# A change to a kernel

A Trainium2 kernel in Tile for eight cores. Each change is traced through the code before it is run; then its result is given, and at the end why.

## The inputs

From the reference program:

~~~python
D_MODEL = 1024
BATCH = 1
SEQ = 512
DEPTH = 1
MIX_WIDTH = D_MODEL
ATT_WIDTH = MIX_WIDTH // 2
ATT_HEAD_DIM = 64
ATT_HEADS = ATT_WIDTH // ATT_HEAD_DIM
ROT_DIM = ATT_HEAD_DIM // 4
ROPE_THETA = 500000.0
MOBA_BLOCK = 256
MOBA_TOPK = 3
Q_CHUNK = 128
MLSTM_WIDTH = MIX_WIDTH - ATT_WIDTH
MLSTM_HEADS = 4
MLSTM_HEAD_DIM = MLSTM_WIDTH // MLSTM_HEADS
MLSTM_CHUNK = 64
CONV_WIDTH = 4
NORM_EPS = 1e-6
IN_SPLITS = (ATT_WIDTH,) * 4 + (MLSTM_WIDTH,) * 5 + (MLSTM_HEADS,) * 2
kernel_name = 'hybrid_moba_mlstm_block'
_drawn_inputs = setup_float32
def setup_float32(seed: int = 0) -> dict:
    key = jax.random.key(0)
    ks = jax.random.split(key, 12)
    f32 = jnp.float32
    nrm = lambda k, shape: jax.random.normal(k, shape, f32)
    in_cols = sum(IN_SPLITS)
    return {
        'x': nrm(ks[0], (BATCH, SEQ, D_MODEL)),
        'pre_norm_g': 1.0 + 0.05 * nrm(ks[1], (DEPTH, D_MODEL)),
        'w_in': nrm(ks[2], (DEPTH, D_MODEL, in_cols)) * D_MODEL ** -0.5,
        'mlstm_i_bias': 0.1 * nrm(ks[3], (DEPTH, MLSTM_HEADS)),
        'mlstm_f_bias': jnp.linspace(3.0, 6.0, MLSTM_HEADS, dtype=f32)[None, :] + 0.01 * nrm(ks[4], (DEPTH, MLSTM_HEADS)),
        'conv_w': nrm(ks[5], (DEPTH, CONV_WIDTH, 2 * MLSTM_WIDTH)) * CONV_WIDTH ** -0.5,
        'conv_b': 0.01 * nrm(ks[6], (DEPTH, 2 * MLSTM_WIDTH)),
        'attn_out_g': 1.0 + 0.05 * nrm(ks[7], (DEPTH, ATT_WIDTH)),
        'mlstm_out_g': 1.0 + 0.05 * nrm(ks[8], (DEPTH, MLSTM_WIDTH)),
        'w_out': nrm(ks[9], (DEPTH, MIX_WIDTH, D_MODEL)) * MIX_WIDTH ** -0.5,
        'post_norm_g': 1.0 + 0.05 * nrm(ks[10], (DEPTH, D_MODEL)),
    }
def setup_float32(seed=0):
    import zlib
    import numpy as np
    out = dict(_drawn_inputs(seed))
    spreads = {}
    factors = {'mlstm_i_bias': 200.0, 'conv_b': 8.0, 'mlstm_out_g': 12.237, 'attn_out_g': 3.435}
    for name, (base, spread) in spreads.items():
        noise = np.random.default_rng([zlib.crc32(name.encode()), seed]).standard_normal(out[name].shape)
        drawn = base * np.exp(spread * noise) if base else spread * noise
        out[name] = jnp.asarray(drawn.astype(out[name].dtype))
    for name, factor in factors.items():
        out[name] = (out[name] * factor).astype(out[name].dtype)
    return out
def setup_inputs():
    return {k: jnp.asarray(v).astype(jnp.bfloat16) for k, v in setup_float32(0).items()}
~~~

## The kernel

This version passes the check below. Lines that stand in the diff are not repeated here, as marked.

~~~python
import numpy as np
import concourse.bass as bass
from concourse import mybir
F32 = mybir.dt.float32
BF = mybir.dt.bfloat16
A = mybir.AluOpType
AF = mybir.ActivationFunctionType
X = mybir.AxisListType.X
EPS = 1e-6
BIG = 1e30
def input_shard_spec():
    return {}
def _rope_tables():
    import ml_dtypes
    half = 8
    inv = np.power(np.float32(500000.0), -np.arange(half, dtype=np.float32) * np.float32(2.0 / 16))
    ang = np.arange(512, dtype=np.float32)[:, None] * inv[None, :]
    cos, sin = np.cos(ang).T, np.sin(ang).T
    c = np.ones((128, 512), np.float32)
    s = np.zeros((128, 512), np.float32)
    r = np.zeros((128, 128), np.float32)
    for h in range(2):
        o = 64 * h
        c[o : o + 8] = cos
        c[o + 8 : o + 16] = cos
        s[o : o + 8] = sin
        s[o + 8 : o + 16] = sin
        for i in range(8):
            r[o + 8 + i, o + i] = -1.0
# ... lines 30 to 35 stand in the diff
    w_out = ins["w_out"][0]
    out = outs[0][0]
    g = nc.gpsimd
    V = nc.vector
    S = nc.scalar
    T = nc.tensor
    from contextlib import ExitStack
    with ExitStack() as es:
        P = es.enter_context(tc.sbuf_pool(name="main", bufs=1))
        PS = es.enter_context(tc.psum_pool(name="psum", bufs=1))
        def sb(shape, dt, name):
            return P.tile(shape, dt, name=name)
        def bank(i, shape, dt=F32):
            return PS.tile(shape, dt, name=f"b{i}")
        xt = sb([128, 4, 1024], BF, "xt")
        xv = x.rearrange("(t p) d -> p t d", p=128)
        wt = sb([128, 8, 642], BF, "wt")
        wv = w_in.rearrange("(k p) c -> p k c", p=128)
        rope = sb([128, 1152], BF, "rope")
        ropeD = nc.inline_tensor(_rope_tables(), name="rope_tab")
        wo = sb([128, 8, 1024], BF, "wo")
        prg = sb([8, 128], BF, "prg")
        prm = sb([12, 128], BF, "prm")
        pbias = sb([128, 2], BF, "pbias")
        pfg = sb([128, 8], F32, "pfg")
        pf = sb([128, 12], F32, "pf")
        gB = sb([128, 512], BF, "gB")
        xres = sb([128, 512], BF, "xres")
# ... lines 64 to 69 stand in the diff
        epst = sb([128, 1], F32, "epst")
        tmp1 = sb([128, 1], F32, "tmp1")
        V.memset(onet[:], 1.0)
        V.memset(epst[:], EPS)
# ... lines 74 to 90 stand in the diff
        ldw(1, 1)
        ldw(0, 0)
# ... lines 93 to 124 stand in the diff
        lnv = sb([128, 4], F32, "lnv")
        rstd = sb([128, 4], F32, "rstd")
# ... lines 127 to 166 stand in the diff
        def attn_arm():
            with tc.sbuf_pool(name="attn", bufs=1) as ap:
# ... lines 169 to 242 stand in the diff
                U = N([128, 128], F32, "U")
# ... lines 244 to 288 stand in the diff
                    T.matmul(sm[:, d:4], onesf[:], sp[:, 0 : 4 - d], start=False, stop=d == 3)
# ... lines 290 to 329 stand in the diff
                    n = 512 - 128 * j
                    sps = sbk[1][:, 384:512] if j == 3 else sbk[j][:, 0:n]
                    T.matmul(sps, kS[:, j * 128 : j * 128 + 128], qS[:, j * 128 : 512], start=True, stop=True)
# ... lines 333 to 357 stand in the diff
                for b in range(2):
                    S.activation(den[:, 2 * b : 2 * b + 2].unsqueeze(2), nps[b][:, :, 128:129], AF.Abs)
                    S.activation(nj[:], nps[b][:, 0, 0:128], AF.Square, scale=128.0 ** -0.5, accum_out=mv[:, 2 * b, 1:2])
# ... lines 361 to 372 stand in the diff
                    src = nps[t // 2][:, t % 2, 0:128]
                    if t % 2 == 0:
                        S.activation(hm[:, t, :], src, AF.Copy, scale=c[:, t : t + 1])
# ... lines 376 to 381 stand in the diff
                        tps[:, 256 * b : 256 * b + 256].rearrange("p (d t) -> p d t", d=4),
                        gh[:, 0:1],
                        G[:, 256 * b : 256 * b + 256].rearrange("p (d t) -> p d t", d=4),
# ... lines 385 to 427 stand in the diff
        mine = sb([128, 512], BF, "mine")
        V.scalar_tensor_tensor(mine[:], yg[:], rb2[:, 0:1], xres[:], A.mult, A.add)
        every = sb([128, 8, 512], BF, "every")
        with tc.collective(replica_groups=[list(range(8))], shared_outs=[every[:]], sems=1) as cc:
            (rsem,) = cc.sems
            cc.remote_dma_broadcast_einops(every[:], mine[:], remote_sem=rsem, repeat="R p f -> S p R f")
            cc.wait_inc(rsem, 16, acquire=[every[:]])
        ov = out.rearrange("(r t) (h c) -> h t r c", r=8, h=2)
        for h in range(2):
            nc.sync.dma_start(out=ov[h], in_=every[64 * h : 64 * h + 64, :, :])
~~~

## The check

Each version is built for the chip and then run in the instruction-level simulator with its race detector on. The run must end, and the outputs must be finite and agree with the reference within bounds. A version can fail by a data race, a semaphore race, a deadlock, NaN or inf, wrong values, a read of memory that it has not written, or a refusal by the build. The simulator fills memory that was never written with NaN and refuses most reads of bytes that still belong to an earlier tile. Tile gives a tile its slot at its first write; tiles of one tag take their slots in the order in which the code first writes them, while other ready work may be reordered; a deadlock over slots is found when the kernel is built. The race detector takes semaphore waits and drains, with what follows from them, as order. Queue order serves between TensorE's matmuls and transposes, except in the row-tile case below; on another engine it does not order a compute instruction's write after an earlier compute instruction's read, whatever the distance. It also counts as data races, when nothing orders them, two engines on one PSUM bank and 32-partition quadrant, reads included; two matmuls from different row tiles of one tiling mode into one bank and quadrant; and two Pool instructions in which different Q7 cores both read or both write the same 16 partitions, the cores being counted from each operand's start partition. A wait on an engine's compute instruction covers its earlier compute instructions. Most reads of SBUF or PSUM bytes last written under another tensor's name are refused, padding included.

## Change 1, to the kernel above

~~~diff
--- before.py
+++ after.py
@@ -30,6 +30,9 @@
             r[o + i, o + 8 + i] = 1.0
     return np.concatenate([c, s, r], axis=1).astype(ml_dtypes.bfloat16)
 def kernel(tc, ins, outs):
+    with tc.manual_schedule():
+        _body(tc, ins, outs)
+def _body(tc, ins, outs):
     nc = tc.nc
     x = ins["x"][0]
     w_in = ins["w_in"][0]
@@ -64,6 +67,8 @@
         nc.sync.dma_start(out=xt[:, 0, :], in_=xv[:, 0, :])
         nc.sync.dma_start(out=xt[:, 1, :], in_=xv[:, 1, :])
         nc.sync.dma_start(out=prg[:], in_=ins["pre_norm_g"][0].rearrange("(k p) -> k p", p=128))
+        for t in range(2, 4):
+            nc.sync.dma_start(out=xt[:, t, :], in_=xv[:, t, :])
         warm = sb([128, 512], BF, "warm")
         V.memset(warm[:], 0.0)
         onet = sb([128, 1], F32, "onet")
@@ -74,17 +79,17 @@
         S.activation(tmp1[:], onet[:], AF.Sqrt)
         idf = sb([128, 128], F32, "idf")
         idb = sb([128, 128], BF, "idb")
+        onesf = sb([128, 128], F32, "onesf")
         g.memset(idf[:], 0.0)
         g.affine_select(out=idf[:], in_=idf[:], compare_op=A.not_equal, fill=1.0, base=0, pattern=[[-1, 128]], channel_multiplier=1)
-        g.tensor_copy(idb[:], idf[:])
+        V.tensor_copy(idb[:], idf[:])
+        g.memset(onesf[:], 1.0)
         pid = nc.partition_id()
         j4 = pid % 4
         base = pid * 128 + (pid // 4) * 1536
         def ldw(gi, pos):
             nc.sync.dma_start(out=wt[:, :, pos * 128 : pos * 128 + 128], in_=wv[:, :, bass.ds(base + 512 * gi, 128)])
         ldw(2, 4)
-        for t in range(2, 4):
-            nc.sync.dma_start(out=xt[:, t, :], in_=xv[:, t, :])
         with nc.allow_non_contiguous_dma(reason="gate columns"):
             nc.sync.dma_start(out=wt[:, :, 640:641], in_=wv[:, :, bass.ds(4608 + j4, 1)])
             nc.sync.dma_start(out=wt[:, :, 641:642], in_=wv[:, :, bass.ds(4612 + j4, 1)])
@@ -93,32 +98,28 @@
         ldw(3, 2)
         nc.sync.dma_start(out=rope[:], in_=ropeD[:, :])
         ldw(4, 3)
-        row = lambda ap: ap.rearrange("(o p) -> o p", o=1)
-        g.dma_start(out=prm[0:1, :], in_=row(ins["attn_out_g"][0, bass.ds(j4 * 128, 128)]))
-        g.dma_start(out=prm[1:2, :], in_=row(ins["mlstm_out_g"][0, bass.ds(j4 * 128, 128)]))
-        cw = ins["conv_w"][0]
-        g.dma_start(out=prm[2:6, :], in_=cw[:, bass.ds(j4 * 128, 128)])
-        g.dma_start(out=prm[6:7, :], in_=row(ins["conv_b"][0, bass.ds(j4 * 128, 128)]))
-        g.dma_start(out=prm[7:11, :], in_=cw[:, bass.ds(j4 * 128 + 512, 128)])
-        g.dma_start(out=prm[11:12, :], in_=row(ins["conv_b"][0, bass.ds(j4 * 128 + 512, 128)]))
+        row = lambda ap, n: ap.rearrange("(o p) -> o p", o=n)
+        c4 = bass.ds(j4 * 128, 128)
+        cw = ins["conv_w"][0].rearrange("j (w c) -> (j w) c", w=2)
+        g.dma_start(out=prm[2:10, :], in_=cw[:, c4])
+        g.dma_start(out=prm[10:12, :], in_=row(ins["conv_b"][0], 2)[:, c4])
         with nc.allow_non_contiguous_dma(reason="small params"):
             g.dma_start(out=pbias[:, 0:1], in_=ins["mlstm_i_bias"][0, bass.ds(j4, 1)].partition_broadcast(128))
             g.dma_start(out=pbias[:, 1:2], in_=ins["mlstm_f_bias"][0, bass.ds(j4, 1)].partition_broadcast(128))
+        g.dma_start(out=prm[0:1, :], in_=row(ins["attn_out_g"][0, c4], 1))
+        g.dma_start(out=prm[1:2, :], in_=row(ins["mlstm_out_g"][0, c4], 1))
         wov = w_out.rearrange("(k p) c -> p k c", p=128)
         for q in range(4):
             nc.sync.dma_start(out=wo[:, 2 * q : 2 * q + 2, :], in_=wov[:, 2 * q : 2 * q + 2, :])
         for h in range(2):
             nc.sync.dma_start(out=gB[64 * h : 64 * h + 64, :], in_=ins["post_norm_g"][0, 512 * h : 512 * h + 512].partition_broadcast(64))
             nc.sync.dma_start(out=xres[64 * h : 64 * h + 64, :], in_=x[bass.ds(pid * 64, 64), 512 * h : 512 * h + 512])
-        onesf = sb([128, 128], F32, "onesf")
         L = sb([128, 128], F32, "L")
         send = sb([128, 8, 66], BF, "send")
         recv = sb([128, 8, 66], BF, "recv")
-        def dummies(bk, n):
-            wp = bank(bk, [128, 512])
+        def dummies(wp, n):
             for _ in range(n):
                 T.matmul(wp[:], warm[:, 0:128], warm[:], start=True, stop=True)
-        dummies(7, 9)
         hT = sb([128, 8, 512], BF, "hT")
         ssA = sb([128, 4], F32, "ssA")
         ssB = sb([128, 4], F32, "ssB")
@@ -127,40 +128,70 @@
         dgx = sb([128, 4, 128], BF, "dgx")
         junk = sb([128, 512], BF, "junk")
         junk2 = sb([128, 512], BF, "junk2")
-        for hf in range(2):
-            tp = [bank((6, 7, 2, 3)[q] if hf else q, [128, 2, 256]) for q in range(4)]
-            for t in (2 * hf, 2 * hf + 1):
-                c = slice(t, t + 1)
-                S.activation(junk[:], xt[:, t, 0:512], AF.Square, accum_out=ssA[:, c])
-                V.tensor_tensor_reduce(junk2[:], xt[:, t, 512:1024], xt[:, t, 512:1024], 1.0 / 1024, EPS, A.mult, A.add, ssB[:, c])
-                S.activation(lnv[:, c], ssA[:, c], AF.Sqrt, scale=1.0 / 1024, bias=ssB[:, c])
-                V.reciprocal(rstd[:, c], lnv[:, c])
-                V.tensor_scalar(dgx[:, t, :], idb[:], rstd[:, c], None, A.mult)
-                if t == 0:
-                    pgp = bank(5, [128, 8], BF)
-                    T.transpose(pgp[:], prg[:], idb[0:8, 0:8])
-                    V.tensor_copy(pfg[:], pgp[:])
+        vps = []
+        wp7 = bank(7, [128, 512])
+        dummies(wp7, 9)
+        pgp = bank(5, [128, 8], BF)
+        T.transpose(pgp[:], prg[:], idb[0:8, 0:8])
+        def stats(t):
+            c = slice(t, t + 1)
+            S.activation(junk[:], xt[:, t, 0:512], AF.Square, accum_out=ssA[:, c])
+            V.tensor_tensor_reduce(junk2[:], xt[:, t, 512:1024], xt[:, t, 512:1024], 1.0 / 1024, EPS, A.mult, A.add, ssB[:, c])
+        def scale(t):
+            c = slice(t, t + 1)
+            S.activation(lnv[:, c], ssA[:, c], AF.Sqrt, scale=1.0 / 1024, bias=ssB[:, c])
+            V.reciprocal(rstd[:, c], lnv[:, c])
+            V.tensor_scalar(dgx[:, t, :], idb[:], rstd[:, c], None, A.mult)
+        def transp(t, tp):
+            for k in range(8):
+                T.matmul(tp[k // 2][:, k % 2, (t % 2) * 128 : (t % 2) * 128 + 128], xt[:, t, k * 128 : k * 128 + 128], dgx[:, t, :], start=True, stop=True)
+        def evac(hf, tp):
+            def one(k, eng):
+                o = hT[:, k, 256 * hf : 256 * hf + 256]
+                i = tp[k // 2][:, k % 2, :]
+                if eng is S:
+                    S.activation(o, i, AF.Copy, scale=pfg[:, k : k + 1])
+                else:
+                    eng.tensor_scalar(o, i, pfg[:, k : k + 1], None, A.mult)
+            def pair(q, eng):
+                o = hT[:, 2 * q : 2 * q + 2, 256 * hf : 256 * hf + 256]
+                eng.tensor_tensor(o, tp[q][:], pfg[:, 2 * q : 2 * q + 2].unsqueeze(2).to_broadcast([128, 2, 256]), A.mult)
+            one(0, S)
+            pair(1, V)
+            one(1, S)
+            one(4, S)
+            pair(3, V)
+            one(5, S)
+        def projv(hf):
+            vp = bank(4 + hf, [128, 2, 130])
+            for t2 in range(2):
+                t = 2 * hf + t2
                 for k in range(8):
-                    T.matmul(tp[k // 2][:, k % 2, (t % 2) * 128 : (t % 2) * 128 + 128], xt[:, t, k * 128 : k * 128 + 128], dgx[:, t, :], start=True, stop=True)
-            for k in range(8):
-                o = hT[:, k, 256 * hf : 256 * hf + 256]
-                if k // 2 % 2 == 0:
-                    S.activation(o, tp[k // 2][:, k % 2, :], AF.Copy, scale=pfg[:, k : k + 1])
-                else:
-                    V.tensor_scalar(o, tp[k // 2][:, k % 2, :], pfg[:, k : k + 1], None, A.mult)
+                    T.matmul(vp[:, t2, :], hT[:, k, t * 128 : t * 128 + 128], wt[:, k, 512:642], start=k == 0, stop=k == 7)
+            return vp
+        tp0 = [bank(q, [128, 2, 256]) for q in range(4)]
+        stats(0)
+        scale(0)
+        V.tensor_copy(pfg[:], pgp[:])
+        transp(0, tp0)
+        stats(1)
+        scale(1)
+        transp(1, tp0)
+        stats(2)
+        scale(2)
+        evac(0, tp0)
+        dummies(wp7, 2)
+        tp1 = [bank((6, 7, 2, 3)[q], [128, 2, 256]) for q in range(4)]
+        stats(3)
+        scale(3)
+        transp(2, tp1)
+        transp(3, tp1)
+        vps.append(projv(0))
+        evac(1, tp1)
+        vps.append(projv(1))
         pfp = bank(0, [128, 12], BF)
         T.transpose(pfp[:], prm[:], idb[0:12, 0:12])
         V.tensor_copy(pf[:], pfp[:])
-        def proj_V(nv):
-            vps = []
-            for hf in range(2):
-                vp = bank(4 + hf, [128, 2, nv])
-                for t2 in range(2):
-                    t = 2 * hf + t2
-                    for k in range(8):
-                        T.matmul(vp[:, t2, :], hT[:, k, t * 128 : t * 128 + 128], wt[:, k, 512 : 512 + nv], start=k == 0, stop=k == 7)
-                vps.append(vp)
-            return vps
         def proj_T(ps, pos):
             for k in range(8):
                 T.matmul(ps, wt[:, k, pos * 128 : pos * 128 + 128], hT[:, k, :], start=k == 0, stop=k == 7)
@@ -169,74 +200,93 @@
                 msk = ap.tile([128, 512], F32, name="msk")
                 g.memset(msk[:], 0.0)
                 g.affine_select(out=msk[:, 384:512], in_=msk[:, 384:512], compare_op=A.is_ge, fill=-BIG, base=0, pattern=[[-1, 128]], channel_multiplier=1)
+                gh = ap.tile([128, 1], F32, name="gh")
+                g.tensor_scalar(gh[:], pf[:, 0:1], 0.5, None, A.mult)
+                g.memset(send[:].bitcast(F32), 0.0)
                 S.activation(tmp1[:], onet[:], AF.Tanh)
-                vps = proj_V(128)
                 vS = ap.tile([128, 4, 128], BF, name="vS")
                 for hf in range(2):
                     S.activation(vS[:, 2 * hf : 2 * hf + 2, :], vps[hf][:, :, 0:128], AF.Copy)
-                qk = []
+                qb = [ap.tile([128, 512], BF, name=f"qb{w}") for w in range(2)]
+                ro = []
                 for w in range(2):
-                    pos = 1 - w
                     ps = bank(2 * w, [128, 512])
-                    proj_T(ps[:], pos)
-                    qb = ap.tile([128, 512], BF, name=f"qb{pos}")
-                    S.activation(qb[:], ps[:], AF.Copy, scale=0.125 if pos == 0 else 1.0)
+                    proj_T(ps[:], 1 - w)
+                    S.activation(qb[w][:], ps[:], AF.Copy, scale=0.125 if w else 1.0)
+                zps = bank(6, [128, 512])
+                proj_T(zps[:], 2)
+                for w in range(2):
                     rp = bank(2 * w + 1, [128, 512])
-                    T.matmul(rp[:], rope[:, 1024:1152], qb[:], start=True, stop=True)
-                    t2 = ap.tile([128, 512], BF, name=f"t2{pos}")
+                    T.matmul(rp[:], rope[:, 1024:1152], qb[w][:], start=True, stop=True)
+                    t1 = ap.tile([128, 512], BF, name=f"t1{w}")
+                    V.tensor_tensor(t1[:], qb[w][:], rope[:, 0:512], A.mult)
+                    t2 = ap.tile([128, 512], BF, name=f"t2{w}")
                     V.tensor_tensor(t2[:], rp[:], rope[:, 512:1024], A.mult)
-                    t1 = ap.tile([128, 512], BF, name=f"t1{pos}")
-                    V.tensor_tensor(t1[:], qb[:], rope[:, 0:512], A.mult)
-                    qr = ap.tile([128, 512], BF, name=f"qr{pos}")
+                    qr = ap.tile([128, 512], BF, name=f"qr{w}")
                     V.tensor_tensor(qr[:], t1[:], t2[:], A.add)
-                    qk.append(qr)
-                kr, qr = qk
-                zps = bank(5, [128, 512])
-                proj_T(zps[:], 2)
+                    ro.append(qr)
+                kr, qr = ro
                 thz = ap.tile([128, 512], F32, name="thz")
                 gz = ap.tile([128, 512], F32, name="gz")
                 S.activation(thz[:], zps[:], AF.Tanh, scale=0.5)
-                V.scalar_tensor_tensor(gz[:], thz[:], 1.0, zps[:], A.add, A.mult)
                 nm = ap.tile([128, 4, 2], F32, name="nm")
                 l = ap.tile([128, 4, 2], F32, name="l")
                 rl = ap.tile([128, 4, 2], F32, name="rl")
                 O = ap.tile([128, 4, 128], BF, name="O")
                 ssq = ap.tile([128, 4], F32, name="ssq")
                 oj = ap.tile([128, 128], F32, name="oj")
-                ops = bank(4, [128, 4, 128])
-                for n_it, i in enumerate((3, 2, 1, 0)):
-                    n = 128 * (i + 1)
-                    for h in range(2):
-                        sl = slice(64 * h, 64 * h + 64)
-                        sps = bank((2 * n_it + h) % 4, [128, 512])
-                        T.matmul(sps[:, 0:n], qr[sl, i * 128 : i * 128 + 128], kr[sl, 0:n], start=True, stop=True)
-                        sm = ap.tile([128, 512], F32, name=f"sm{n_it % 2}{h}")
-                        V.tensor_tensor_reduce(sm[:, 0:n], sps[:, 0:n], msk[:, 512 - n : 512], -1.0, 3.0e38, A.add, A.min, nm[:, i, h : h + 1])
-                        p = ap.tile([128, 512], BF, name=f"p{n_it % 2}{h}")
-                        S.activation(p[:, 0:n], sm[:, 0:n], AF.Exp, scale=-1.0, bias=nm[:, i, h : h + 1], accum_out=l[:, i, h : h + 1])
-                        V.reciprocal(rl[:, i, h : h + 1], l[:, i, h : h + 1])
-                        ptp = bank(6 + h, [128, 4, 128], BF)
-                        for jb in range(i + 1):
-                            T.transpose(ptp[:, jb, :], p[:, jb * 128 : jb * 128 + 128], idb[:])
-                        pT = ap.tile([128, 4, 128], BF, name=f"pT{n_it % 2}{h}")
-                        V.tensor_copy(pT[:, 0 : i + 1, :], ptp[:, 0 : i + 1, :])
-                        for jb in range(i + 1):
-                            T.matmul(ops[:, i, sl], pT[:, jb, :], vS[:, jb, sl], start=jb == 0, stop=jb == i)
-                        V.tensor_scalar(O[:, i, sl], ops[:, i, sl], rl[:, i, h : h + 1], None, A.mult)
-                    S.activation(oj[:], O[:, i, :], AF.Square, accum_out=ssq[:, i : i + 1])
-                tps = bank(5, [128, 512], BF)
+                ops = bank(3, [128, 4, 128])
+                order = [(i, h) for i in (3, 2, 1, 0) for h in range(2)]
+                tps = None
+                def score(n):
+                    i, h = order[n]
+                    w = 128 * (i + 1)
+                    sl = slice(64 * h, 64 * h + 64)
+                    sps = bank(n % 2, [128, 512])
+                    T.matmul(sps[:, 0:w], qr[sl, i * 128 : i * 128 + 128], kr[sl, 0:w], start=True, stop=True)
+                    sm = ap.tile([128, 512], F32, name=f"sm{n % 2}")
+                    V.tensor_tensor_reduce(sm[:, 0:w], sps[:, 0:w], msk[:, 512 - w : 512], -1.0, 3.0e38, A.add, A.min, nm[:, i, h : h + 1])
+                    p = ap.tile([128, 512], BF, name=f"p{n % 2}")
+                    S.activation(p[:, 0:w], sm[:, 0:w], AF.Exp, scale=-1.0, bias=nm[:, i, h : h + 1], accum_out=l[:, i, h : h + 1])
+                    return p
+                def mix(n, p):
+                    i, h = order[n]
+                    sl = slice(64 * h, 64 * h + 64)
+                    ptp = bank((2, 7)[n % 2], [128, 4, 128], BF)
+                    for jb in range(i + 1):
+                        T.transpose(ptp[:, jb, :], p[:, jb * 128 : jb * 128 + 128], idb[:])
+                    pT = ap.tile([128, 4, 128], BF, name=f"pT{n % 2}")
+                    V.tensor_copy(pT[:, 0 : i + 1, :], ptp[:, 0 : i + 1, :])
+                    V.reciprocal(rl[:, i, h : h + 1], l[:, i, h : h + 1])
+                    return pT
+                def pv(n, pT):
+                    i, h = order[n]
+                    sl = slice(64 * h, 64 * h + 64)
+                    for jb in range(i + 1):
+                        T.matmul(ops[:, i, sl], pT[:, jb, :], vS[:, jb, sl], start=jb == 0, stop=jb == i)
+                    V.tensor_scalar(O[:, i, sl], ops[:, i, sl], rl[:, i, h : h + 1], None, A.mult)
+                    if h == 1:
+                        S.activation(oj[:], O[:, i, :], AF.Square, accum_out=ssq[:, i : i + 1])
+                prev = None
+                for n in range(8):
+                    p = score(n)
+                    if n == 0:
+                        V.scalar_tensor_tensor(gz[:], thz[:], 1.0, zps[:], A.add, A.mult)
+                    if prev is not None:
+                        pv(n - 1, mix(n - 1, prev))
+                    prev = p
+                pv(7, mix(7, prev))
+                tps = bank(6, [128, 512], BF)
                 for i in (3, 2, 1, 0):
                     T.transpose(tps[:, i * 128 : i * 128 + 128], O[:, i, :], idb[:])
-                gh = ap.tile([128, 1], F32, name="gh")
-                g.tensor_scalar(gh[:], pf[:, 0:1], 0.5, None, A.mult)
-                V.scalar_tensor_tensor(
-                    send[:, :, 0:64], tps[:].rearrange("p (d t) -> p d t", d=8), gh[:, 0:1], gz[:].rearrange("p (d t) -> p d t", d=8), A.mult, A.mult
-                )
                 sv = send[:].rearrange("p (t h) f -> p t h f", h=2)
                 for h in range(2):
                     sl = slice(64 * h, 64 * h + 64)
                     V.tensor_copy(sv[sl, :, h, 64:65], ssq[sl, :].unsqueeze(2))
                     V.tensor_tensor(sv[sl, :, h, 65:66], ssq[sl, :].unsqueeze(2), sv[sl, :, h, 64:65], A.subtract)
+                V.scalar_tensor_tensor(
+                    send[:, :, 0:64], tps[:].rearrange("p (d t) -> p d t", d=8), gh[:, 0:1], gz[:].rearrange("p (d t) -> p d t", d=8), A.mult, A.mult
+                )
         def mlstm_arm():
             with tc.sbuf_pool(name="ml", bufs=1) as ap:
                 N = lambda shape, dt, name: ap.tile(shape, dt, name=name)
@@ -244,45 +294,43 @@
                 tri = N([128, 128], F32, "tri")
                 zero = N([128, 1], F32, "zero")
                 bias2 = N([128, 2], F32, "bias2")
-                g.affine_select(out=U[:], in_=onesf[:], compare_op=A.is_ge, fill=0.0, base=0, pattern=[[1, 128]], channel_multiplier=-1)
-                g.tensor_copy(bias2[:], pbias[:])
                 vS = N([128, 4, 129], BF, "vS")
-                g.memset(vS[:, :, 128:129], 1.0)
-                g.memset(zero[:], 0.0)
-                ub = {}
+                onesb = N([128, 512], BF, "onesb")
+                ub, dg = {}, {}
                 for pos in (1, 0):
                     ub[pos] = N([128, 515], BF, f"ub{pos}")
-                    g.memset(ub[pos][:, 0:3], 0.0)
-                dg = {}
-                onesb = N([128, 512], BF, "onesb")
-                for pos in (1, 0):
                     dg[pos] = N([128, 5, 128], BF, f"dg{pos}")
-                    o = 2 + 5 * pos
-                    g.tensor_tensor(dg[pos][:], idf[:].unsqueeze(1).to_broadcast([128, 5, 128]), pf[:, o : o + 5].unsqueeze(2).to_broadcast([128, 5, 128]), A.mult)
-                    if pos == 1:
-                        g.memset(onesb[:], 1.0)
+                gh = N([128, 1], F32, "gh")
+                g.tensor_copy(bias2[:], pbias[:])
+                g.affine_select(out=U[:], in_=onesf[:], compare_op=A.is_ge, fill=0.0, base=0, pattern=[[1, 128]], channel_multiplier=-1)
+                g.memset(zero[:], 0.0)
+                g.memset(ub[1][:, 0:3], 0.0)
+                g.memset(ub[0][:, 0:3], 0.0)
+                g.memset(onesb[:], 1.0)
+                g.memset(vS[:, :, 128:129], 1.0)
+                def taps(pos):
+                    g.tensor_tensor(
+                        dg[pos][:], idf[:].unsqueeze(1).to_broadcast([128, 5, 128]), pf[:, 2 + pos : 12 : 2].unsqueeze(2).to_broadcast([128, 5, 128]), A.mult
+                    )
+                taps(1)
                 g.memset(tri[:], BIG)
                 g.affine_select(out=tri[:], in_=tri[:], compare_op=A.is_gt, fill=0.0, base=0, pattern=[[-1, 128]], channel_multiplier=1)
-                gh = N([128, 1], F32, "gh")
+                taps(0)
                 g.tensor_scalar(gh[:], pf[:, 1:2], 0.25, None, A.mult)
-                S.activation(tmp1[:], onet[:], AF.Softplus)
-                vps = proj_V(130)
                 gp = N([128, 2, 4], F32, "gp")
+                sp = N([128, 4], F32, "sp")
                 vraw = N([128, 4, 128], F32, "vraw")
                 vsum = N([128, 4], F32, "vsum")
+                nvm = N([128, 4], F32, "nvm")
+                S.activation(tmp1[:], onet[:], AF.Softplus)
                 for b in range(2):
                     V.tensor_tensor(
                         gp[:, :, 2 * b : 2 * b + 2], vps[b][:, :, 128:130].rearrange("p t w -> p w t"), bias2[:].unsqueeze(2).to_broadcast([128, 2, 2]), A.add
                     )
-                fv = gp[:, 1, :]
-                sp = N([128, 4], F32, "sp")
-                S.activation(sp[:], fv, AF.Softplus, scale=-1.0)
+                S.activation(sp[:], gp[:, 1, :], AF.Softplus, scale=-1.0)
                 S.activation(tmp1[:], onet[:], AF.Tanh)
-                for t in range(4):
-                    S.activation(vraw[:, t, :], vps[t // 2][:, t % 2, 0:128], AF.Copy, accum_out=vsum[:, t : t + 1])
-                nvm = N([128, 4], F32, "nvm")
-                g.tensor_scalar(nvm[:], vsum[:], -1.0 / 128, None, A.mult)
-                g.tensor_tensor(vS[:, :, 0:128], vraw[:], nvm[:].unsqueeze(2).to_broadcast([128, 4, 128]), A.add)
+                kps = bank(0, [128, 512])
+                proj_T(kps[:], 1)
                 sm = bank(6, [128, 16])
                 T.matmul(sm[:, 0:4], U[:], sp[:], start=True, stop=False)
                 for d in (1, 2, 3):
@@ -290,40 +338,55 @@
                 acol, Bc = N([128, 4], F32, "acol"), N([128, 4], F32, "Bc")
                 V.tensor_tensor(acol[:], gp[:, 0, :], sm[:, 0:4], A.add)
                 V.tensor_copy(Bc[:], sm[:, 0:4])
+                S.activation(ub[1][:, 3:515], kps[:], AF.Copy)
+                qps = bank(2, [128, 512])
+                proj_T(qps[:], 0)
                 aB = bank(7, [128, 512])
                 for t in range(4):
                     T.matmul(aB[:, t * 128 : t * 128 + 128], acol[:, t : t + 1].to_broadcast([128, 128]), idf[:], start=True, stop=True)
                 Mr = N([128, 512], F32, "Mr")
                 V.tensor_tensor_scan(Mr[:], aB[:], zero[:, 0:1].to_broadcast([128, 512]), 0.0, A.max, A.max)
+                th, r, cps = {}, {}, {}
+                for pos in (1, 0):
+                    th[pos] = N([128, 512], F32, f"th{pos}")
+                    r[pos] = N([128, 512], BF, f"r{pos}")
+                def conv(pos):
+                    cps[pos] = bank(3 - 2 * pos, [128, 512])
+                    T.matmul(cps[pos][:], dg[pos][:, 4, :], onesb[:], start=True, stop=False)
+                    for jj in range(4):
+                        T.matmul(cps[pos][:], dg[pos][:, jj, :], ub[pos][:, jj : jj + 512], start=False, stop=jj == 3)
+                def silu(pos):
+                    V.scalar_tensor_tensor(r[pos][:], th[pos][:], 1.0, cps[pos][:], A.add, A.mult)
+                conv(1)
+                S.activation(ub[0][:, 3:515], qps[:], AF.Copy)
+                conv(0)
+                S.activation(th[1][:], cps[1][:], AF.Tanh, scale=0.5)
+                for t in range(4):
+                    S.activation(vraw[:, t, :], vps[t // 2][:, t % 2, 0:128], AF.Copy, accum_out=vsum[:, t : t + 1])
+                g.tensor_scalar(nvm[:], vsum[:], -1.0 / 128, None, A.mult)
+                g.tensor_tensor(vS[:, :, 0:128], vraw[:], nvm[:].unsqueeze(2).to_broadcast([128, 4, 128]), A.add)
+                mt, em = N([128, 4], F32, "mt"), N([128, 4], F32, "em")
+                MD = N([128, 4, 128], F32, "MD")
+                E = N([128, 4, 640], F32, "E")
                 sm2 = bank(6, [128, 16])
                 for t in range(4):
                     T.matmul(sm2[:, t : t + 1], Mr[0:1, t * 128 : t * 128 + 128], onesf[0:1, 0:1], start=True, stop=True)
-                mt, em = N([128, 4], F32, "mt"), N([128, 4], F32, "em")
-                MD = N([128, 4, 128], F32, "MD")
-                E = N([128, 4, 640], F32, "E")
+                silu(1)
                 for j in range(4):
                     V.scalar_tensor_tensor(MD[:, j, :], Mr[:, j * 128 : j * 128 + 128], acol[:, j : j + 1], tri[:], A.subtract, A.add)
-                    if j < 3:
-                        S.activation(E[:, j, 128 : 512 - 128 * j], Mr[:, (j + 1) * 128 :], AF.Exp, scale=-1.0, bias=acol[:, j : j + 1])
-                S.activation(E[:, :, 0:128], MD[:], AF.Exp, scale=-1.0)
+                S.activation(th[0][:], cps[0][:], AF.Tanh, scale=0.5)
+                silu(0)
+                for j in range(3):
+                    S.activation(E[:, j, 128 : 512 - 128 * j], Mr[:, (j + 1) * 128 :], AF.Exp, scale=-1.0, bias=acol[:, j : j + 1])
+                    if j == 0:
+                        S.activation(E[:, :, 0:128], MD[:], AF.Exp, scale=-1.0)
                 V.tensor_tensor(mt[:], Bc[:], sm2[:, 0:4], A.subtract)
                 S.activation(em[:], mt[:], AF.Exp)
-                res = []
-                for w in range(2):
-                    pos = 1 - w
-                    ps = bank(2 * w, [128, 512])
-                    proj_T(ps[:], pos)
-                    S.activation(ub[pos][:, 3:515], ps[:], AF.Copy)
-                    cps = bank(2 * w + 1, [128, 512])
-                    T.matmul(cps[:], dg[pos][:, 4, :], onesb[:], start=True, stop=False)
-                    for jj in range(4):
-                        T.matmul(cps[:], dg[pos][:, jj, :], ub[pos][:, jj : jj + 512], start=False, stop=jj == 3)
-                    th = N([128, 512], F32, f"th{pos}")
-                    S.activation(th[:], cps[:], AF.Tanh, scale=0.5)
-                    r = N([128, 512], BF, f"r{pos}")
-                    V.scalar_tensor_tensor(r[:], th[:], 1.0, cps[:], A.add, A.mult)
-                    res.append(r)
-                kS, qS = res
+                ops_ = bank(0, [128, 512])
+                proj_T(ops_[:], 2)
+                tho = N([128, 512], F32, "tho")
+                S.activation(tho[:], ops_[:], AF.Tanh, scale=0.5)
+                kS, qS = r[1], r[0]
                 wS = []
                 sbk = {0: bank(1, [128, 512]), 1: bank(3, [128, 512]), 2: bank(7, [128, 512])}
                 for j in range(4):
@@ -333,25 +396,18 @@
                     w = N([128, n], BF, f"w{j}")
                     V.scalar_tensor_tensor(w[:], sps, 0.25 * 128 ** -0.5, E[:, j, 0:n], A.mult, A.mult)
                     wS.append(w)
+                zps = bank(2, [128, 512])
+                proj_T(zps[:], 3)
+                thz = N([128, 512], F32, "thz")
+                S.activation(thz[:], zps[:], AF.Tanh, scale=0.5)
+                S.activation(tmp1[:], onet[:], AF.Sqrt)
                 nps = [bank(4 + b, [128, 2, 129]) for b in range(2)]
                 for t in range(4):
                     for j in range(t + 1):
                         T.matmul(nps[t // 2][:, t % 2, :], wS[j][:, (t - j) * 128 : (t - j) * 128 + 128], vS[:, j, :], start=j == 0, stop=j == t)
-                gt = []
-                for pos in (2, 3):
-                    ps = bank(2 * pos - 4, [128, 512])
-                    proj_T(ps[:], pos)
-                    th = N([128, 512], F32, f"th{pos}")
-                    S.activation(th[:], ps[:], AF.Tanh, scale=0.5)
-                    if pos == 2:
-                        gt.append(th)
-                    else:
-                        gz = N([128, 512], F32, "gz")
-                        V.scalar_tensor_tensor(gz[:], th[:], 1.0, ps[:], A.add, A.mult)
-                S.activation(tmp1[:], onet[:], AF.Sqrt)
-                G = N([128, 512], F32, "G")
-                V.scalar_tensor_tensor(G[:], gt[0][:], 1.0, gz[:], A.add, A.mult)
-                den, r, r2, vr, lv, rs, c = (N([128, 4], F32, n) for n in ("den", "r", "r2", "vr", "lv", "rs", "c"))
+                wp0 = bank(7, [128, 512])
+                dummies(wp0, 8)
+                den, rr, r2, vr, lv, rs, c = (N([128, 4], F32, n) for n in ("den", "rr", "r2", "vr", "lv", "rs", "c"))
                 nj = N([128, 128], F32, "nj")
                 st = N([128, 2, 6], F32, "st")
                 mv = N([128, 4, 2], F32, "mv")
@@ -361,12 +417,12 @@
                     V.bn_stats(st[:, b, :], nps[b][:, 1, 0:128])
                     V.bn_aggr(mv[:, 2 * b + 1, :], st[:, b, :])
                 V.tensor_tensor(den[:], den[:], em[:], A.max)
-                V.reciprocal(r[:], den[:])
-                V.tensor_tensor(r2[:], r[:], r[:], A.mult)
+                V.reciprocal(rr[:], den[:])
+                V.tensor_tensor(r2[:], rr[:], rr[:], A.mult)
                 V.tensor_tensor(vr[:], mv[:, :, 1], r2[:], A.mult)
                 S.activation(lv[:], vr[:], AF.Sqrt, bias=epst[:, 0:1])
                 V.reciprocal(rs[:], lv[:])
-                V.tensor_tensor(c[:], rs[:], r[:], A.mult)
+                V.tensor_tensor(c[:], rs[:], rr[:], A.mult)
                 hm = N([128, 4, 128], BF, "hm")
                 tps = bank(6, [128, 512], BF)
                 for t in range(4):
@@ -376,6 +432,10 @@
                     else:
                         V.tensor_scalar(hm[:, t, :], src, c[:, t : t + 1], None, A.mult)
                     T.transpose(tps[:, t * 128 : t * 128 + 128], hm[:, t, :], idb[:])
+                gz = N([128, 512], F32, "gz")
+                G = N([128, 512], F32, "G")
+                V.scalar_tensor_tensor(gz[:], thz[:], 1.0, zps[:], A.add, A.mult)
+                V.scalar_tensor_tensor(G[:], tho[:], 1.0, gz[:], A.add, A.mult)
                 for b in range(2):
                     V.scalar_tensor_tensor(
                         send[:, 4 * b : 4 * b + 4, 0:64],
@@ -385,43 +445,47 @@
                         A.mult,
                         A.mult,
                     )
-        g.memset(onesf[:], 1.0)
-        g.memset(send[:].bitcast(F32), 0.0)
-        g.memset(L[:], 0.0)
-        for d in (-64, 0, 64):
-            g.affine_select(out=L[:], in_=L[:], compare_op=A.not_equal, fill=1.0, base=d, pattern=[[-1, 128]], channel_multiplier=1)
+                g.memset(send[:, :, 64:66], 0.0)
         with tc.If(pid < 4) as cmp:
             attn_arm()
         with cmp.Else():
             mlstm_arm()
+        g.memset(L[:], 0.0)
+        for d in (-64, 0, 64):
+            g.affine_select(out=L[:], in_=L[:], compare_op=A.not_equal, fill=1.0, base=d, pattern=[[-1, 128]], channel_multiplier=1)
         with tc.collective(replica_groups=[list(range(8))], shared_outs=[recv[:]], sems=1) as cc:
             (rsem,) = cc.sems
             cc.remote_dma_broadcast_einops(recv[:], send[:], remote_sem=rsem, rearrange="R p S f -> S p R f")
             cc.wait_inc(rsem, 16, acquire=[recv[:]])
         S.activation(tmp1[:], onet[:], AF.Sqrt)
-        dummies(7, 8)
+        wp1 = bank(7, [128, 512])
+        dummies(wp1, 7)
         ya = bank(0, [128, 512])
         ym = bank(1, [128, 512])
-        for ps, k0 in ((ym, 4), (ya, 0)):
+        sm = bank(2, [128, 2])
+        sr = sb([128, 1], F32, "sr")
+        ra, ra2 = sb([128, 1], F32, "ra"), sb([128, 1], F32, "ra2")
+        yms, y, yg = sb([128, 512], F32, "yms"), sb([128, 512], F32, "y"), sb([128, 512], F32, "yg")
+        def outp(ps, k0):
             for k in range(k0, k0 + 4):
                 for h in range(2):
                     T.matmul(ps[64 * h : 64 * h + 64, :], recv[:, k, 0:64], wo[:, k, 512 * h : 512 * h + 512], start=k == k0, stop=k == k0 + 3)
-        sr = sb([128, 1], F32, "sr")
         V.reduce_sum(sr[:], recv[:, 0:4, 64:66], axis=mybir.AxisListType.XY)
-        sm = bank(2, [128, 2])
+        outp(ym, 4)
         T.matmul(sm[:, 0:1], L[:], sr[:], start=True, stop=True)
-        ra, ra2 = sb([128, 1], F32, "ra"), sb([128, 1], F32, "ra2")
+        outp(ya, 0)
         S.activation(ra[:], sm[:, 0:1], AF.Sqrt, scale=1.0 / 512, bias=epst[:, 0:1])
         V.reciprocal(ra2[:], ra[:])
-        yms, y, yg = sb([128, 512], F32, "yms"), sb([128, 512], F32, "y"), sb([128, 512], F32, "yg")
         S.activation(yms[:], ym[:], AF.Copy)
-        V.scalar_tensor_tensor(y[:], ya[:], ra2[:, 0:1], yms[:], A.mult, A.add)
-        sy = sb([128, 1], F32, "sy")
+        sy = sb([128, 2], F32, "sy")
         yj = sb([128, 512], F32, "yj")
-        S.activation(yj[:], y[:], AF.Square, accum_out=sy[:])
+        sm2 = bank(3, [128, 2])
+        for h in range(2):
+            sl = slice(256 * h, 256 * h + 256)
+            V.scalar_tensor_tensor(y[:, sl], ya[:, sl], ra2[:, 0:1], yms[:, sl], A.mult, A.add)
+            S.activation(yj[:, sl], y[:, sl], AF.Square, accum_out=sy[:, h : h + 1])
+            T.matmul(sm2[:, 0:1], L[:], sy[:, h : h + 1], start=h == 0, stop=h == 1)
         V.tensor_tensor(yg[:], y[:], gB[:], A.mult)
-        sm2 = bank(3, [128, 2])
-        T.matmul(sm2[:, 0:1], L[:], sy[:], start=True, stop=True)
         rb, rb2 = sb([128, 1], F32, "rb"), sb([128, 1], F32, "rb2")
         S.activation(rb[:], sm2[:, 0:1], AF.Sqrt, scale=1.0 / 1024, bias=epst[:, 0:1])
         V.reciprocal(rb2[:], rb[:])
~~~

### Trace

1. Hunks in order.
- `kernel` wraps `_body` in `tc.manual_schedule()`.
- The xt DMAs for t=2,3 move up; `onesf` moves up with its memset; `idb` is copied by V.
- prm rows are reordered: conv_w to 2:10, conv_b to 10:12.
- `dummies` takes a tile. The norm stage splits into stats/scale/transp/evac/projv; vps (banks 4, 5) is now made before the If.
- Attention: banks 0 to 3, 6, 7; score/mix/pv are software-pipelined; the send memset moves into the arm.
- mLSTM: `taps` with strided pf, both convolutions moved up, gates reordered, `r` becomes a dict, the late reciprocal becomes `rr`, and `send[:, :, 64:66]` is zeroed at the end.
- Tail: L is built after the If, bank 7 dummies are 7, `outp` is reordered, sy becomes [128,2].

2. Parameters. `"j (w c) -> (j w) c", w=2` on [4,1024] has strides 1024 and 512, so it merges to [8,512]; `cw[:, c4]` is [8,128], and prm row 2+2j+w holds tap j of half w. conv_b as [2,512] fills rows 10 and 11. Rows 0 and 1 come from the two gains. All 12 rows are written before `T.transpose(pfp[:], prm[:], idb[0:12, 0:12])`. `pf[:, 2 + pos : 12 : 2]` gives 2,4,6,8,10 for pos 0 and 3,5,7,9,11 for pos 1: four taps and the bias, five columns as `dg` wants. The old columns 2:7 and 7:12 held the same halves. The mapping agrees.

3. Norm stage, bank by bank. wp7 holds bank 7 for 9 matmuls, then 2 more after `evac(0, tp0)`. tp1[1] also uses bank 7, but its first write is in `transp(2, tp1)`, later in code. tp1[2] and tp1[3] take banks 2 and 3 after evac(0) has read tp0. pgp (bank 5) is read by the pfg copy before `projv(1)` writes bank 5. pfp takes bank 0 after tp0[0]. No tile is used after its tag's successor is first written.
Does evac cover all k? S does 0, 1, 4, 5; the pairs do 2, 3 and 6, 7. `pair` has shape [128,2,256] on output, PSUM input and broadcast pfg: one PSUM input and one SBUF input, within the Trainium skill's PSUM limit of one PSUM tensor for VectorE.

4. `projv(0)` reads hT columns 0:256 only, which evac(0) wrote; `projv(1)` reads 256:512 after evac(1). wt 512:642 is filled by ldw(2,4) and the two gate-column DMAs. In a bank the t2=1 start clears the bits of t2=0, whose group is already finished, so sums stand.

5. Attention banks. k takes 0, q 2, z 6, the rotations 1 and 3. score(n) uses n%2: bank 0 after qb0 has been read, bank 1 after t20 has been read. mix uses 2 and 7, both free. ops takes 3, first written in pv(0), after the rotation t21 read it. gz reads zps at n=0, well before tps takes bank 6.
Do `p` slots cross? n=0 writes p0; n=1 writes p1, then mix(0) reads p0; n=2 writes p0 again, after that read. n=7 writes p1 after mix(5) at n=6; mix(7) follows the loop. pT alternates with both uses in one trip. No slot cycle arises.

6. Row tiles: score contracts 64 rows at `sl`. n even means h=0 and bank 0; n odd means h=1 and bank 1. Two row tiles of the 64-row mode therefore never share a bank.

7. Scale `0.125 if w else 1.0`: w=0 projects pos 1 (k, scale 1), w=1 projects pos 0 (q, 0.125). `kr, qr = ro` matches. gh is made from pf[:, 0:1], already written.

8. vps across the If. Banks 4 and 5 are written outside and read in both arms. Could nps in the Else wait on a release that comes too late? In code order the last vps read is the vraw loop in the Else, before `nps = [bank(4 + b, ...)]` is first written. The first arm starts no tile on banks 4 or 5: zps moved to 6 and ops to 3. Hence the only successor sits after all readers in both arms. How a release is placed around an If is not printed; nothing in the order demands a cycle.

9. mLSTM banks in sequence. 0: kps (read into ub1), then ops_. 2: qps (read into ub0), then zps, read by gz late with no successor in the arm. 6: sm (read by acol, Bc), sm2 (read by mt), tps. 7: aB (scan), sbk[2] (w2), wp0. 1 and 3: cps[1], cps[0], read by tanh and silu, then sbk[0], sbk[1]. Every successor's first write follows the previous tile's last read. j=3 uses columns 384:512 of sbk[1], disjoint from j=1's 0:384.

10. mLSTM values. conv reads ub[pos] up to column 514; 0:3 come from Pool memsets and 3:515 from S. kS=r[1], qS=r[0] as before. E's diagonal is filled by the j==0 trip after all four MD are written; off-diagonals go through j=2. vS gets its ones column and then 0:128 before nps. Tile names r1, r0, r2, rr are distinct. G = (tho+1)(thz+1)z, with 0.25 in gh, unchanged.

11. Is send whole in each arm? Attention zeroes all 528 fp32 words, then V fills 0:64 and the selected entries of 64:66. mLSTM writes d 0:4 and 4:8 over 0:64 and Pool zeroes 64:66. All 66 columns are defined. onesf is set before U and the sm matmuls read it; Pool has no PSUM operand anywhere new, and the new Pool operands start at partition 0.

12. Tail. Banks 7, 0, 1, 2, 3 follow finished tiles. L is complete before the sr matmul. sy columns 0 and 1 hold the halves' square sums; matmuls with start at h=0 and stop at h=1 add them in sm2 with nothing else in bank 3 between. yg reads both halves of y. `ra`, `yms` precede their uses.

13. Deadlock in fixed order: every engine wait noted above points to an earlier line, for example `V.tensor_copy(pfg...)` on the transpose printed before it. Queue order with earlier-only dependences cannot close a cycle. Manual order concerns scheduling; Tile still derives semaphores from accesses, and no printed line removes them.

14. Forecast: no fault follows from the printed lines. The riskiest new access is vps read in both arms with nps reusing banks 4 and 5; the vraw loop before nps, and the first arm's starting no tile on those banks, close it. The version should pass.

Verdict before the run: it passes the check (chance of passing: 83 in 100).

### Result

The version deadlocked.

~~~text
concourse.bass_interp.DeadlockException: Deadlock detected!
Tile b4_671 (needed by I-673, InstMatmult from kernel.py::407) is waiting for a slot of tag 'b4' (without tag= or offset=, a tile's tag is its name) of pool 'psum' (bufs=1); all of that tag's slots are held by b4_256.
If the tiles on a line above must be live at the same time, raise bufs= for their tag or give some of them another tag.
Core 0, ins I-674, InstMatmult from kernel.py::407 deadlocked waiting for instruction I-673, InstMatmult from kernel.py::407 to start in instruction I-674
Core 0, ins I-675, InstMatmult from kernel.py::407 deadlocked waiting for instruction I-673, InstMatmult from kernel.py::407 to start in instruction I-675
Core 0, ins I-681, InstMatmult from kernel.py::407 deadlocked waiting for instruction I-678, InstMatmult from kernels/tile_own_a
~~~

## Trying a fix

The message says that `b4_671`, first written by matmul I-673 at line 407, waits for the only slot of `b4`, held by `b4_256`. Line 407 is the `nps` matmul. `b4_256` is the tile of `projv(0)`, which the change moved before `tc.If`, while both arms read it. Although the `vraw` loop reads it before `nps`, a tile from outside likely gets its release only after the whole If/Else. Its successor inside the Else then waits for the join, which waits for the arm. `projv(1)` and `nps[1]` repeat this on `b5`. The message is cut inside its I-681 line. A repair can take two tags whose holders are finished arm tiles: 0 after `tho`, 1 after `w0`. Bank 2 still holds `zps`; 6 and 7 serve `tps` and the dummies. The hoist stays.

~~~diff
--- before.py
+++ after.py
@@ -402,5 +402,5 @@
                 S.activation(thz[:], zps[:], AF.Tanh, scale=0.5)
                 S.activation(tmp1[:], onet[:], AF.Sqrt)
-                nps = [bank(4 + b, [128, 2, 129]) for b in range(2)]
+                nps = [bank(b, [128, 2, 129]) for b in range(2)]
                 for t in range(4):
                     for j in range(t + 1):
~~~

Neither arm now starts a tile on banks 4 or 5, so no slot inside an arm waits for `vps`. In the Else, `ops_` is read by its Tanh and `sbk[0]` by the `w0` product before `nps` is first written; `ya` and `ym` come after the join. The space total stays at eight banks. The remaining risk is a hidden race or value fault elsewhere in this large change, since the deadlock stopped the run first. Chance of passing: 84 in 100.

The patched version passed the check.

The run confirms that moving `nps` to banks 0 and 1 ends the slot wait and bares no second fault; where the release falls was not tested alone, and the patched version was not run on a chip. The patch cures the fault and keeps the hoist. It adds one wait: the first `nps` matmul now also waits for the `tho` Tanh to read `ops_`. Bank 3, whose holder is also finished, would serve too. No other place needs mending.

## Why change 1 failed

A tile is released once, after all its accessors, and an If arm is ordered as one closed unit. That rule comes from the framework's behaviour; the message does not print where the release falls. Before the change each arm called `proj_V` itself, so the `vps` tiles and their successors (`ops` and `zps` in one arm, `nps` in the other) were written, read and freed inside one arm. After it, the release of `vps` has accessors in both arms and falls outside them, while the first `nps` matmul waits for it inside the Else.

On a chip. The build stops while the instructions are being ordered, so no program exists and nothing reaches a chip.

The trace in hindsight. Step 8 raised exactly the right question about `vps` and closed it with "nothing in the order demands a cycle". It took the slot to be free after the last read in code order, inside the Else arm. The printed code showed the pattern: `vps = []` and `projv` stand before the If, `vps[hf]` and `vps[b]` are read in the two arms, and `bank(4 + b` stands inside the Else, with bufs=1. The patched version differs in that last line alone.

Step 13 repeated the error in "Queue order with earlier-only dependences cannot close a cycle": a slot wait depends on a release, which need not come earlier. Step 9's claim about successors skipped tags `b4` and `b5`. Step 14 called the access the riskiest and relied on step 8.

Step 11 also miscounts: `send` is [128, 8, 66] in bf16, 528 elements per partition, so its F32 view has 264 words per partition, not 528. That slip changes nothing.

To carry over. When a change moves a tile's first write in front of an If and leaves its readers in the arms, check whether an arm first writes another tile of that tag while such outer tiles hold all the tag's slots (here the only one): the outer tile's slot is not free inside the arm, even after its last read there.
